# A change to a kernel

A Trainium2 kernel in raw Bass. Each change is traced through the code before it is run; then its result is given, and at the end why.

## The inputs

From the reference program:

~~~python
D_MODEL = 1024
BATCH = 1
SEQ = 512
DEPTH = 2
GRID_W = 64
CTX_LEN = 256
EPS = 1e-6
ROPE_BASE = 10000.0
QBLK = 128
GQA_HEADS = 4
GQA_KV_HEADS = 2
GQA_GROUP = GQA_HEADS // GQA_KV_HEADS
GQA_DIM = 64
NA_HEADS = 4
NA_DIM = 64
NA_WIN_ROWS = 8
NA_WIN_COLS = 16
DIFF_HEADS = 4
DIFF_QK_DIM = 32
DIFF_V_DIM = 64
MLA_HEADS = 4
MLA_NOPE = 64
MLA_ROPE = 32
MLA_V = 64
MLA_Q_LORA = 192
MLA_KV_LORA = 128
MIX_WIDTH = GQA_HEADS * GQA_DIM + NA_HEADS * NA_DIM + DIFF_HEADS * DIFF_V_DIM + MLA_HEADS * MLA_V
IN_SPLITS = (
    GQA_HEADS * GQA_DIM, GQA_KV_HEADS * GQA_DIM, GQA_KV_HEADS * GQA_DIM,
    NA_HEADS * NA_DIM, NA_HEADS * NA_DIM, NA_HEADS * NA_DIM,
    DIFF_HEADS * 2 * DIFF_QK_DIM, DIFF_HEADS * 2 * DIFF_QK_DIM, DIFF_HEADS * DIFF_V_DIM,
    MLA_Q_LORA, MLA_KV_LORA, MLA_ROPE,
)
IN_COLS = sum(IN_SPLITS)
N_EXPERTS = 16
MOE_GROUPS = 4
EXPERTS_PER_GROUP = N_EXPERTS // MOE_GROUPS
MOE_TOPK_GROUPS = 1
MOE_TOPK = 2
D_EXPERT = 256
D_SHARED = 256
~~~

The reference program's inputs, by name, type and shape:

~~~text
x: float32 [1, 512, 1024]
c: float32 [1, 1024]
ctx: float32 [1, 256, 1024]
c_ctx: float32 [1024]
w_mod: float32 [2, 1024, 6144]
b_mod: float32 [2, 6144]
norm_mix: float32 [2, 1024]
norm_ffn: float32 [2, 1024]
w_in: float32 [2, 1024, 2400]
w_out: float32 [2, 1024, 1024]
gqa_q_norm: float32 [2, 64]
gqa_k_norm: float32 [2, 64]
na_rel_bias: float32 [2, 4, 15, 31]
diff_lq1: float32 [2, 32]
diff_lk1: float32 [2, 32]
diff_lq2: float32 [2, 32]
diff_lk2: float32 [2, 32]
diff_subln: float32 [2, 64]
mla_q_norm: float32 [2, 192]
mla_w_q_up: float32 [2, 192, 384]
mla_kv_norm: float32 [2, 128]
mla_w_kv_up: float32 [2, 128, 512]
router_w: float32 [1024, 16]
router_b: float32 [16]
moe_w_gate: float32 [2, 16, 1024, 256]
moe_w_up: float32 [2, 16, 1024, 256]
moe_w_down: float32 [2, 16, 256, 1024]
shared_w_gate: float32 [2, 1024, 256]
shared_w_up: float32 [2, 1024, 256]
shared_w_down: float32 [2, 256, 1024]
final_norm: float32 [1024]
~~~

## The kernel

This version passes the check below. Parts that the changes do not touch are left out, as marked.

~~~python
import math
from contextlib import ExitStack
import numpy as np
import concourse.bass as bass
from concourse import mybir
ALU = mybir.AluOpType
ACT = mybir.ActivationFunctionType
AX = mybir.AxisListType
F32 = mybir.dt.float32
BF16 = mybir.dt.bfloat16
I32 = mybir.dt.int32
U32 = mybir.dt.uint32
P = 128
D = 1024
DEPTH = 2
SEQ = 512
CTX = 256
NTOK = SEQ + CTX
T = NTOK // P
TL = SEQ // P
TC = CTX // P
KT = D // P
GRID_W = 64
GRID_H = SEQ // GRID_W
EPS = 1e-6
IN_COLS = 2400
MCH = 512
NMCH = 6 * D // MCH
NE = 16
NG = 4
DE = 256
BIG = 1e30
TOPK = 2
ALONE = (1, 0)
NBK = [-(-((TOPK * n + NE * (P - 1)) // P - a) // 2) * 2 + a for n, a in zip((NTOK, SEQ), ALONE)]
# ... lines 36 to 38 left out
PANELS = [[(2048, 352)], [(1024, 256), (1792, 256)], [(0, 512)], [(1280, 512)], [(512, 512)]]
PANEL_W = [sum(w for _, w in runs) for runs in PANELS]
PANEL_SLOT = [1, 0, 1, 0, 1]
# ... lines 42 to 51 left out
def rounds_of(l):
    out = []
    for u in range(NTU + 4):
        for half in range(2):
            for kind, lag in LAGS[half]:
                if 0 <= u - lag < T and not (l and u - lag >= TL and kind in ("q", "mq")):
                    out.append((u, half, kind, u - lag))
# ... lines 59 to 61 left out
ROUND_NO = [{(kind, j): n for n, (_, _, kind, j) in enumerate(rounds)} for rounds in ROUNDS]
ROUND_V = [sum(kind == "q" for _, _, kind, _ in rounds) for rounds in ROUNDS]
ROUND_S = [len(rounds) - v for rounds, v in zip(ROUNDS, ROUND_V)]
MODS_AT = {3: 4, 6: 5, 9: 6}
FAR = 7
FAR_STEPS = {4: 8, 6: 9, 7: 10, 9: 11}
# ... lines 68 to 73 stand in the diff
HALF = NTOK // 2
SL_NK, SL_NQ, SL_AK, SL_AQ, SL_DK, SL_DQ, SL_MK, SL_MQ, NSL = 0, 2, 4, 5, 7, 9, 11, 14, 18
V_A, V_N, V_D, V_M, V_W = 0, 128, 384, 640, 896
NEAR_W = 32
NEAR_K = NEAR_W * GRID_H
NEAR_AT = 512 - NEAR_K
# ... lines 80 to 83 left out
STEPS = [("d", 0), ("g", 0), ("d", 1), ("n", 0), ("d", 2), ("m", 0), ("d", 3), ("n", 1), ("g", 1), ("m", 1)]
# ... lines 85 to 90 left out
CARRIERS = [("d", 3), ("m", 1)]
# ... lines 92 to 104 left out
    width = 0
# ... lines 106 to 116 left out
        half = rot // 2
# ... lines 118 to 130 left out
    for v, (t, first) in enumerate(NEAR):
# ... lines 132 to 156 left out
def program(nc, A, out):
    table, at = constants()
    cst_d = nc.inline_tensor(table, name="shape_constants").ap()
    dram = lambda n, s, d=F32: nc.dram_tensor(n, s, d, kind="Internal").ap()
    x_in = [A["tokens"]] + [dram(f"x_in{l}", (NTOK, D)) for l in range(1, DEPTH)]
# ... lines 162 to 164 left out
    REL_RUN = REL_D * GRID_H
# ... lines 166 to 170 left out
    with ExitStack() as ctx:
        sb = lambda n, s, d=F32: ctx.enter_context(nc.sbuf_tensor(n, s, d))
        pb = lambda n, s: ctx.enter_context(nc.psum_tensor(n, s, F32))
        sem = lambda n: ctx.enter_context(nc.semaphore(n))
        cst = sb("cst", [P, table.shape[1]])
        C = lambda n: cst[:, at[n][0]:at[n][1]]
        ident, ones = C("ident"), C("ones")
# ... lines 178 to 182 left out
        modcol = sb("modcol", [P, 2, 2, KT])
# ... lines 184 to 221 left out
        hT = take(KT, NTOK)
# ... lines 223 to 231 left out
        panel = [slot[PANEL_SLOT[p]][:, :, 0:PANEL_W[p]] for p in range(len(PANELS))]
# ... lines 233 to 237 left out
        UM = [take(352) for _ in range(T)]
        UG = [take(384) for _ in range(3)]
# ... lines 240 to 249 left out
        UD = [take(512) for _ in range(2)]
        stD = [stM[b][:, 0:512] for b in range(2)]
        take = region(VALS_START)
        x_first = xt + [take(D) for _ in range(T - 2)]
        assert take.at[0] <= QKV_END
        take = region(WIN_END)
        mod_row0, mod_norm0 = take(NMCH, MODQ), take(4, MODQ)
# ... lines 257 to 277 left out
        def mod_norm_at(l, half):
            return (mod_norm1 if l and not half else mod_norm0)[:, 2 * half:2 * half + 2]
# ... lines 280 to 305 left out
        D_COPIES = 2 * 2 * 2
# ... lines 307 to 335 left out
        SW = DE + NE
# ... lines 337 to 360 left out
        score, selb, oh0, oh1, both, tmp16, tots, offs, posn = [take(T, NE) for _ in range(9)]
# ... lines 362 to 376 left out
        LATE_FIRST = 2
# ... lines 378 to 393 left out
        S0, S1, PT = pb("S0", [P, 1024]), pb("S1", [P, 1024]), pb("PT", [P, 1024])
        B6, B7 = pb("B6", [P, 512]), pb("B7", [P, 512])
        ubank = [S0[:, 0:512], S0[:, 512:1024], S1[:, 0:512], S1[:, 512:1024]]
        gbank = [B7, B6, S0[:, 0:512], S0[:, 512:1024], S1[:, 0:512], S1[:, 512:1024]]
        late_bank = [(PT[:, 0:512], PT[:, 512:1024]), (S0[:, 0:512], S0[:, 512:1024]), (B6[:, :], B7[:, :]), (S1[:, 0:512], S1[:, 512:1024])]
        rbank = [B7[:, :], PT[:, 0:512], PT[:, 512:1024]]
        consts_in, tables_in, cond_in = sem("consts_in"), sem("tables_in"), sem("cond_in")
        cs_ready = sem("cs_ready")
        zeros_set, rel_step = sem("zeros_set"), sem("rel_step")
        c_sum = sem("c_sum")
        late_hot_set, late_y, pool_y = sem("late_hot_set"), sem("late_y"), sem("pool_y")
# ... lines 405 to 413 stand in the diff
                 "xa_in", "scored", "neg_max", "exp_done", "rinv_ready", "comb_done", "p_tr", "pt_v", "pt_s", "pv_done", "o_v", "o_s",
                 "v_o", "d_stat", "d_rs", "rinv_wide", "d_fin", "op_mm", "res_mul", "x1_ready", "x1_sq",
# ... lines 416 to 421 left out
                 *[f"c_y_in{t}" for t in range(T)], "c_x_in", "v_c", "c_x3", "c_stored0", "c_stored1", "c_sq", "c_rs"]
        s = {n: sem(n) for n in NAMES}
        e_x_in = [[sem(f"e_x_in{b}_{l}") for b in range(2)] for l in range(DEPTH)]
# ... lines 425 to 430 stand in the diff
            return sum(ROUND_S[:l]) + len(kinds) - v, sum(ROUND_V[:l]) + v
        def wait_round(eng, l, r):
# ... lines 433 to 515 left out
        def _(sp):
            first = at["ident"][1]
            for l in range(DEPTH):
                g = lambda t: t + T * l
                def mod_rows(l, n0, n1, halves):
                    for r in range(2):
                        sp.dma_start(mod_rows_at(l, n0)[r:P:32, n0:n1], A["b_mod"][l].rearrange("(n q c) -> q n c", q=4, c=MODQ)[:, n0:n1]).then_inc(s["mod_rows_in"], 16)
                        for half in halves:
                            gain = A[("norm_mix", "norm_ffn")[half]][l]
                            sp.dma_start(mod_norm_at(l, half)[r:P:32], gain.rearrange("(n q c) -> q n c", q=4, c=MODQ)).then_inc(s["mod_rows_in"], 16)
                def mod_load(l, n, free):
                    if free:
                        sp.wait_ge(s["mod_mm"], free + NMCH * l)
                    src = A["w_mod"][l].rearrange("(p k) n -> p k n", k=KT)[:, :, span(n * MCH, MCH)]
                    sp.dma_start(mod_w[l][n], src).then_inc(s[f"mod_w_in{mod_in(l, n)[0]}"], 16)
                def mod_store(l):
                    sp.wait_ge(s["mod_row"], NMCH * l + FAR)
                    for r in range(2):
                        sp.dma_start(mod_d[l][r, 2 * D:FAR * MCH].rearrange("(n q c) -> q n c", q=4, c=MODQ),
                                     mod_row0[r:P:32, 4:FAR]).then_inc(s["mod_stored"], 16)
# ... lines 536 to 542 stand in the diff
                    sp.wait_ge(s["mod_stored"], 64 * (l + 1))
                def win_load(l, p, after=None):
                    if after is not None:
                        sp.wait_ge(s["u_mm"], UNIT0[l] + after)
                    w_in = A["w_in"][l].rearrange("(k p) n -> p k n", k=KT)
# ... lines 548 to 553 stand in the diff
                def gain_load(l):
                    for n, w in enumerate(("diff_lq1", "diff_lk1", "diff_lq2", "diff_lk2")):
                        sp.dma_start(lamb[:, n, :], A[w][l].partition_broadcast(P)).then_inc(s["lam_in"], 16)
                    for h in range(2):
                        sp.dma_start(subg[64 * h:64 * h + 64, :], A["diff_subln"][l].rearrange("(p o) -> p o", o=1)).then_inc(s["lam_in"], 16)
                    for h in range(6):
                        gain = A["gqa_q_norm"] if h < 4 else A["gqa_k_norm"]
                        sp.dma_start(gains[:, h, :], gain[l].partition_broadcast(P)).then_inc(s["wsmall_in"], 16)
                    sp.dma_start(lgain[:, 0:192], A["mla_q_norm"][l].partition_broadcast(P)).then_inc(s["wsmall_in"], 16)
                    sp.dma_start(lgain[:, 192:320], A["mla_kv_norm"][l].partition_broadcast(P)).then_inc(s["wsmall_in"], 16)
                def small_load(l):
# ... lines 565 to 580 stand in the diff
                    small_load(0)
                    sp.wait_ge(zeros_set, 3)
                    sp.dma_start(rel_d.rearrange("o (a c) -> (o a) c", a=P), relpad).then_inc(rel_step, 16)
                    for n in range(5, 7):
                        mod_load(0, n, n)
                    win_load(0, 2, T)
                    sp.wait_ge(rel_step, 16)
                    for qr in range(GRID_H):
                        dst = rel_d[0].rearrange("(q l d r) -> q l d r", q=GRID_H, l=DEPTH * 4, r=GRID_H)[qr, :, 16:47, :]
                        src = A["na_rel_bias"].rearrange("l h d r -> (l h) d r")[:, :, 7 - qr:15 - qr]
                        sp.dma_start(dst, src).then_inc(rel_step, 16)
                    mod_load(0, 7, 7)
# ... lines 593 to 597 left out
                else:
                    mod_rows(1, LATE, NMCH, (1,))
                    sp.wait_ge(s["xn_done"], 2 * T - 2)
# ... lines 601 to 776 left out
        def _(act):
            act.dma_start(csrc[:, 0, :], A["c"].rearrange("a (p k) -> (a p) k", k=KT)).then_inc(cond_in, 16)
            act.dma_start(csrc[:, 1, :], A["c_ctx"].rearrange("(p k) -> p k", k=KT)).then_inc(cond_in, 16)
            first = at["ident"][1]
            act.dma_start(cst[:, 0:first], cst_d[:, 0:first]).then_inc(consts_in, 16)
# ... lines 782 to 784 left out
            for r in range(2):
                act.dma_start(mod_row0[r:P:32], A["b_mod"][0].rearrange("(n q c) -> q n c", q=4, c=MODQ)).then_inc(s["mod_rows_in"], 16)
                for half in range(2):
                    gain = A[("norm_mix", "norm_ffn")[half]][0]
                    act.dma_start(mod_norm_at(0, half)[r:P:32], gain.rearrange("(n q c) -> q n c", q=4, c=MODQ)).then_inc(s["mod_rows_in"], 16)
            for l in range(DEPTH):
                g = lambda t: t + T * l
                def square(t):
# ... lines 793 to 809 stand in the diff
                    act.wait_ge(s["u_mm"], UNIT0[l] + u + 1)
                    bank = ubank[u % 4]
                    if p == 0:
                        c0 = 192 if ko else 0
                        ins = act.activation(UM[t][:, c0:352], bank[:, c0:352], ACT.Copy)
                    if p == 1:
# ... lines 816 to 819 left out
                        ins = act.activation(vals[:, t, V_N:V_N + 512], bank, ACT.Copy)
                    if p == 2:
# ... lines 822 to 825 left out
                        ins = act.activation(UG[t % 3][:, c0:384], bank[:, c0:384], ACT.Copy)
                    if p == 3:
# ... lines 828 to 832 left out
                        ins = act.activation(UD[t % 2][:, c0:512], bank[:, c0:512], ACT.Copy)
                    ins.then_inc(s["u_evac"], 1)
                def evac_nb(n):
# ... lines 836 to 840 left out
                    act.activation(to, nb_bank(n)[:, 0:c1 - c0], ACT.Copy, scale=1.0 if kind == "k" else 64 ** -0.5).then_inc(s["u_evac"], 1)
# ... lines 842 to 845 left out
                def evac_round(r, kind, j):
                    bank, here, ko = rbank[r % 3], slice(j * P, j * P + P), keys_only(l, j)
                    by_slot = lambda n: bank[:, 0:n * P].rearrange("p (n c) -> p n c", n=n)
                    act.wait_ge(s["round_tr"], ROUND0[l] + r + 1)
                    if kind == "lor":
                        if not ko:
                            act.activation(lorT[0:96, 0:2, :], bank[0:96, 0:256].rearrange("p (n c) -> p n c", n=2), ACT.Copy)
                        ins = act.activation(lorT[:, 2, :], bank[:, 256:384], ACT.Copy)
                    if kind == "kv":
                        k3 = bank.rearrange("p (h c) -> p h c", h=4)
                        act.activation(stM[j % 2][:, 0:256].rearrange("p (h c) -> p h c", h=4), k3[:, :, 0:64], ACT.Copy)
                        ins = act.activation(vals[:, j, V_M:V_M + 256].rearrange("p (h c) -> p h c", h=4), k3[:, :, 64:128], ACT.Copy)
                    if kind in ("mk", "mq"):
                        sl, n = (SL_MK, 3) if kind == "mk" else (SL_MQ, 4)
                        ins = act.activation(qk[:, sl:sl + n, here], by_slot(n), ACT.Copy)
                    if kind == "g":
                        n = 1 if ko else 3
                        ins = act.activation(qk[:, SL_AK:SL_AK + n, here], by_slot(n), ACT.Copy)
                    if kind == "d":
                        ins = act.activation(qk[:, SL_DK:SL_DK + 2, here], by_slot(2), ACT.Copy)
                        if not ko:
                            ins = act.activation(qk[:, SL_DQ:SL_DQ + 2, here], bank[:, 256:512].rearrange("p (n c) -> p n c", n=2), ACT.Copy, scale=32 ** -0.5)
# ... lines 868 to 879 stand in the diff
                    evac_rounds(u, 0)
                    evac_unit(u)
# ... lines 882 to 887 left out
                def exps(t, k):
                    nk, n = keys_of(t, STEPS[k][0]), NS * g(t) + k
                    for m in range(2):
# ... lines 891 to 894 left out
                        to, src = p_buffer(k, m)[:, 0:nk], (S0, S1)[m][:, c0:c0 + nk]
                        if in_halves(t, k):
                            to, src = to.rearrange("p (a c) -> p a c", a=2), halves_of((S0, S1)[m])
# ... lines 898 to 901 left out
                def out_product(t, k):
                    kind, i = STEPS[k]
                    nk = keys_of(t, kind)
                    width = nk + P * (kind != "d") + P * ((kind, i) in CARRIERS)
# ... lines 906 to 988 left out
        def _(pe):
            pe.wait_ge(cs_ready, 3)
            for l in range(DEPTH):
                g = lambda t: t + T * l
                def mod_product(l, n, bank):
                    which, count = mod_in(l, n)
                    pe.wait_ge(s[f"mod_w_in{which}"], count)
                    for k in range(KT):
                        for q in range(4):
                            mm = pe.matmul(bank[32 * q:32 * q + 32, 0:MODQ], cs[:, k, :], mod_w[l][n][:, k, q * MODQ:(q + 1) * MODQ],
                                           start=k == 0, stop=k == KT - 1)
                    mm.then_inc(s["mod_mm"], 1)
                def mod_sum(n, bank):
                    pe.wait_ge(s["mod_acc"], n - V_MODS[0] + 1)
                    for q in range(4):
# ... lines 1004 to 1018 stand in the diff
                    tr.then_inc(s["hT_tr"], 1)
                def idle_products(n=8, bank=S1):
# ... lines 1021 to 1035 stand in the diff
                            prep_round(r, kind, j)
                def prep_round(r, kind, j):
                    bank, ko = rbank[r % 3], keys_only(l, j)
                    if r >= 3:
                        wait_round(pe, l, r - 3)
                    if kind == "lor":
                        pe.wait_ge(s["lor_ready"], g(j) + 1)
                        if not ko:
                            pe.transpose(bank[0:96, 0:P], lor[j % 2][:, 0:96], ident)
                            pe.transpose(bank[0:96, P:2 * P], lor[j % 2][:, 96:192], ident)
                        pe.transpose(bank[:, 2 * P:3 * P], lor[j % 2][:, 192:320], ident).then_inc(s["round_tr"], 1)
                    if kind == "q":
                        wait_round(pe, l, ROUND_NO[l]["lor", j])
                        for k in range(2):
                            mm = pe.matmul(bank[:, 0:384], lorT[0:96, k, :], wqu[0:96, k, :], start=k == 0, stop=k == 1)
                        mm.then_inc(s["round_tr"], 1)
                    if kind == "kv":
                        wait_round(pe, l, ROUND_NO[l]["lor", j])
                        pe.matmul(bank, lorT[:, 2, :], wkvu, start=True, stop=True).then_inc(s["round_tr"], 1)
                    def copies(src, n, width):
                        for i in range(n):
                            tr = pe.transpose(bank[0:width, i * P:(i + 1) * P], src[:, i * width:(i + 1) * width], ident)
                        tr.then_inc(s["round_tr"], 1)
# ... lines 1059 to 1071 left out
                def unit(u):
                    p, t = divmod(u, T)
                    c0 = (192, 0, 256, 256)[p] if keys_only(l, t) else 0
# ... lines 1075 to 1083 stand in the diff
                        pe.wait_ge(s["u_evac"], UNIT0[l] + u - 3)
                    for half in range(2):
                        for k in range(4 * half, 4 * half + 4):
                            mm = pe.matmul(ubank[u % 4][:, c0:PANEL_W[p]], hT[:, k, t * P:(t + 1) * P], panel[p][:, k, c0:],
                                           start=k == 0, stop=k == KT - 1)
                        if half:
                            mm.then_inc(s["u_mm"], 1)
                        if not half and u + 1 < T:
                            transpose_x(u + 1)
                        if mod is not None and not half:
                            pe.wait_ge(s["mod_row"], NMCH * l + mod)
# ... lines 1095 to 1099 left out
                def nb_unit(n):
                    kind, i, c0, c1 = NB_UNITS[l][n]
                    if n == 0:
                        pe.wait_ge(s["win_in"][4], 16 * len(PANELS[4]) * (l + 1))
                    pe.wait_ge(s["u_evac"], UNIT0[l] + NTU + (n - 3 if n < NB_AHEAD else min(n, 6)))
                    if n == 6:
                        pe.wait_ge(s["mod_row"], NMCH * l + FAR_STEPS[4] + 1)
# ... lines 1107 to 1113 left out
                for u in range(NTU):
                    if u == 7:
                        pe.wait_ge(s["wsmall_in"], 16 * 10 * (l + 1))
# ... lines 1117 to 1122 left out
                def score(t, k):
# ... lines 1124 to 1126 left out
                    cols = slice(t * P, t * P + P)
                    r0 = 64 * (i % 2)
                    if kind == "d":
                        maps = [(slice(r0 + 32 * m, r0 + 32 * m + 32), SL_DK + i // 2, SL_DQ + i // 2) for m in range(2)]
                    if kind == "g":
                        maps = [(slice(64 * m, 64 * m + 64), SL_AK, SL_AQ + i) for m in range(2)]
                    if kind == "n":
                        maps = [(slice(64 * m, 64 * m + 64), SL_NK + i, SL_NQ + i) for m in range(2)]
                    if kind == "m":
                        maps = [(slice(64 * m, 64 * m + 64), SL_MK + i, SL_MQ + i) for m in range(2)]
                    to = NEAR_AT if near else 0
# ... lines 1138 to 1144 stand in the diff
                        pe.wait_ge(s["u_evac"], UNIT0[l] + NTU + NB_FOR[i])
                    if k in (5, 9):
                        pe.wait_ge(s["o_s"], S_JOBS * g(t) + (1 if k == 5 else 2))
                        pe.matmul(S0[:, STAT_AT:STAT_AT + 2], dSq, C("mean64"), start=True, stop=True)
                    if on_four(t, k):
                        for m in range(2):
                            rows, ks, qs = maps[m]
                            pe.matmul((S0, S1)[m][:, 0:HALF], qk[rows, qs, cols], qk[rows, ks, 0:HALF], start=True, stop=True)
                        for m in range(2):
                            rows = slice(64 - r0 + 32 * m, 96 - r0 + 32 * m)
                            mm = pe.matmul((S0, S1)[m][:, 512:512 + HALF], d_queries[i // 2][rows, cols], d_keys[i // 2][rows, :], start=True, stop=True)
                        mm.then_inc(s["scored"], 2)
                        return
                    if kind == "m":
                        parts = [(0, HALF, 0), (HALF, NTOK, 512)] if t < TL else [(SEQ, NTOK, 0)]
                        for c0, c1, to in parts:
                            for m in range(2):
                                rows, ks, qs = maps[m]
                                pe.matmul((S0, S1)[m][:, to:to + c1 - c0], qk[rows, qs, cols], qk[rows, ks, c0:c1], start=True, stop=False)
                        for n_, (c0, c1, to) in enumerate(parts):
                            for m in range(2):
                                rows = slice(64 * m + 32 * n_, 64 * m + 32 * n_ + 32)
                                mm = pe.matmul((S0, S1)[m][:, to:to + c1 - c0], qk[rows, SL_MQ + 2 + i, cols], qk[rows, SL_MK + 2, c0:c1], start=False, stop=True)
                        mm.then_inc(s["scored"], 2)
# ... lines 1169 to 1200 left out
                def values(t, job):
# ... lines 1202 to 1216 left out
                    for j in range(nk // P):
# ... lines 1218 to 1221 left out
                        for m in range(2):
                            mm = pe.matmul(B6[64 * m:64 * m + 64, 0:P], rows[:, 64 * m:64 * m + 64],
                                           bufs[m][:, j * P:j * P + P], start=j == 0, stop=j == nk // P - 1)
                    mm.then_inc(s["pv_done"], 1)
                def out_piece(t, piece):
                    c, at_ = divmod(piece, KT)
                    j = CHUNK_ORDER[at_]
                    if at_ == 0 and c and t == tiles_of(l) - 1:
                        pe.wait_ge(s["o_v"], V_JOBS * (g(t) + 1))
                        pe.wait_ge(s["o_s"], S_JOBS * (g(t) + 1))
                    elif at_ == 0:
                        pe.wait_ge(s["res_mul"], 2 * g(t) + c)
                    if c == 0:
                        kind, i = [job for job in CHUNK if CHUNK[job] == j][0]
                        if kind == "c":
                            pe.wait_ge(s["d_fin"], FINALS * g(t) + i + 1)
# ... lines 1238 to 1244 stand in the diff
                pe.wait_ge(s["mod_row"], NMCH * l + FAR)
                mod_product(l, FAR, B6)
                pe.wait_ge(s["u_evac"], UNIT0[l] + NTU + NB_AHEAD)
                wait_all_rounds(pe, l)
                nt = tiles_of(l)
                for n in range(NS * nt + 3):
# ... lines 1251 to 1253 left out
                    if n == NS:
                        pe.wait_ge(s["u_evac"], UNIT0[l + 1])
                        pe.wait_ge(s["wout_in"], 48 * (l + 1))
                        pe.wait_ge(s["mod_row"], NMCH * (l + 1))
# ... lines 1258 to 1505 left out
                    pool.tensor_tensor(rstd[:, t:t + 1], meansq[:, t:t + 1], halfs[:, 0:1], ALU.pow).then_inc(s["rstd_ready"], 1)
# ... lines 1507 to 1639 left out
        def _(dve):
            dve.memset(cs[:, :, :], 0.0).then_inc(cs_ready, 1)
            dve.memset(mod_row0, 0.0).then_inc(zeros_set, 1)
# ... lines 1643 to 1651 left out
                dve.tensor_tensor(cs[:, :, r], csrc[:, r, :], ctmp[:, r, :], ALU.mult).then_inc(cs_ready, 1)
            for l in range(DEPTH):
                g = lambda t: t + T * l
# ... lines 1655 to 1677 stand in the diff
                    n = (2, 8)[half]
# ... lines 1679 to 1697 stand in the diff
                        which, count = mod_in(1, n)
                        dve.wait_ge(s[f"mod_w_in{which}"], count)
                        ins = dve.tensor_scalar(acc, w, cs[:, k, 0:1], None, ALU.mult)
                    else:
                        ins = dve.scalar_tensor_tensor(acc, w, cs[:, k, 0:1], acc, ALU.mult, ALU.add)
                    if k == KT - 1:
                        ins.then_inc(s["mod_acc"], 1)
                    else:
                        prep_ch.done(ins).sync()
# ... lines 1707 to 1781 left out
                def diff_apply(t):
                    b = t % 2
                    dve.wait_ge(s["u_evac"], UNIT0[l] + 3 * T + t + 1)
# ... lines 1785 to 1788 left out
                    for half in range(1 if keys_only(l, t) else 2):
                        src = UD[b][:, 256 - 256 * half:512 - 256 * half]
                        rope(prep_ch, heads_of(src, 8), t, 32, 8, [(0, 8, heads_of(stD[b][:, 256 * half:256 * half + 256], 8))])
                        prep_ch.sync()
                    dve.sem_inc(s["d_ready"], 1)
# ... lines 1794 to 1807 stand in the diff
                    if u == 5:
                        dve.wait_ge(tables_in, 16 * (l + 1))
# ... lines 1810 to 2285 left out
                def c_late(t):
                    dve.wait_ge(s["v_c"], Y_SUMS[0] * l + TOPK * (t + 1) - (t == TL - 1))
                    for c in range(2):
                        dve.wait_ge(late_y, 2 * (late_tiles[0] * l + t) + c + 1)
                        ins = dve.tensor_tensor(x3[t][:, c * 512:(c + 1) * 512], late_bank[t][c], x3[t][:, c * 512:(c + 1) * 512], ALU.add)
# ... lines 2291 to 2297 stand in the diff
                if l < DEPTH - 1:
                    c_late(0)
                    c_late(1)
                    normalise(1, 0)
                    for t in range(nt):
                        evac_hT(1, t)
                        if t + 2 < nt:
                            c_first(t + 2)
                        if t + 1 < nt:
                            normalise(1, t + 1)
# ... lines 2308 to 2330 left out
    arrays, A = {}, {}
# ... lines 2332 to 2337 left out
        A[name] = nc.dram_tensor(f"in_{name}", a.shape, mybir.dt.from_np(a.dtype), kind="ExternalInput").ap()
# ... lines 2339 to 2342 left out
~~~

## The check

Each version is built for the chip and then run in the instruction-level simulator with its race detector on. The run must end, and the outputs must be finite and agree with the reference within bounds. A version can fail by a data race, a semaphore race, a deadlock, NaN or inf, wrong values, a read of memory that it has not written, or a refusal by the build. The simulator fills memory that was never written with NaN and refuses most reads of bytes that still belong to an earlier tile.

## Change 1, to the kernel above

~~~diff
--- before.py
+++ after.py
@@ -68,6 +68,8 @@
 MODQ = MCH // 4
 LATE = 4
 EVAC_S = 4
+SPLIT = 4
+FIRST_CHUNKS = (0, 2, 1, 3)
 MODS_LATE = {9: 4, 12: 5, 17: 6}
 V_MODS = range(4, 7)
 V_MOD_AT = {u: [(V_MODS[(2 * (u - 3) + i) // KT], (2 * (u - 3) + i) % KT) for i in range(2)] for u in range(3, 3 + KT * len(V_MODS) // 2)}
@@ -405,9 +407,9 @@
         last_d, last_y = sem("last_d"), sem("last_y")
         copies_in = sem("copies_in")
         wout_late_in = sem("wout_late_in")
-        X_IN = ["x_in0", "x_in1"] + ["x_rest_in"] * (T - 2)
+        X_IN = [f"x_in{t}" for t in range(SPLIT)] + ["x_rest_in"] * (T - SPLIT)
         NAMES = ["mod_w_in0", "mod_w_in1", "mod_w_in2", "mod_w_in3", "mod_rows_in", "mod_mm", "mod_row", "mod_gain", "mod_stored",
-                 "mod_tr", "modcol_set", "wsmall_in", *sorted(set(X_IN)), "ssq", "rstd_ready", "xn_done", "hT_tr", "hT_evac", "hT_evac_v", "u_mm", "u_evac",
+                 "mod_tr", "modcol_set", "wsmall_in", "x_in0", "x_in1", "x_rest_in", "ssq", "rstd_ready", "xn_done", "hT_tr", "hT_evac", "hT_evac_v", "u_mm", "u_evac",
                  "m_stats", "m_r", "lor_ready", "k_ready", "k_copied", "g_stats", "g_r", "g_ready", "d_ready",
                  "round_tr", "round_s", "round_v", "v_prep", "pool_step",
                  "bias_in", "lam_in", "bias_ready", "wout_in", "vec_in", "small_exp", "v_lam",
@@ -425,6 +427,7 @@
         x_piece_in = [sem(f"x_piece_in{a}") for a in range(3)] + [e_x_in[1][0]]
         e_stored = [[sem(f"e_stored{b}_{l}") for b in range(2)] for l in range(DEPTH)]
         s["win_in"] = [sem(f"win_in{p}") for p in range(len(PANELS))]
+        s["x_in2"], s["x_in3"], first_half_in = wout_late_in, copies_in, s["c_x_in"]
         def rounds_done(l, r):
             kinds = [kind for _, _, kind, _ in ROUNDS[l][:r + 1]]
             v = sum(kind == "q" for kind in kinds)
@@ -536,7 +539,7 @@
                     sp.wait_ge(s["mod_stored"], 64 * l + 32)
                 def far_store(l):
                     sp.wait_ge(s["mod_row"], NMCH * (l + 1))
-                    sp.wait_ge(s["mod_gain"], 2 * l + 2)
+                    sp.wait_ge(s["mod_gain"], 2 * l + 3)
                     for r in range(2):
                         sp.dma_start(mod_d[l][r, FAR * MCH:6 * D].rearrange("(n q c) -> q n c", q=4, c=MODQ),
                                      far_row[r:P:32]).then_inc(s["mod_stored"], 16)
@@ -548,6 +551,12 @@
                     at_ = 0
                     for first, width in PANELS[p]:
                         sp.dma_start(panel[p][:, :, at_:at_ + width], w_in[:, :, first:first + width]).then_inc(s["win_in"][p], 16)
+                        at_ += width
+                def first_panel_load(ks, landed):
+                    w_in = A["w_in"][0].rearrange("(k p) n -> p k n", k=KT)
+                    at_ = 0
+                    for first, width in PANELS[0]:
+                        sp.dma_start(panel[0][:, ks, at_:at_ + width], w_in[:, ks, first:first + width]).then_inc(landed, 16)
                         at_ += width
                 def x_load(t):
                     sp.dma_start(x_first[t], x_in[0][t * P:(t + 1) * P, :]).then_inc(s[X_IN[t]], 16)
@@ -565,16 +574,19 @@
                     sp.dma_start(wqu[0:96], A["mla_w_q_up"][l].rearrange("(k p) n -> p k n", p=96)).then_inc(s["wsmall_in"], 16)
                     sp.dma_start(wkvu, A["mla_w_kv_up"][l]).then_inc(s["wsmall_in"], 16)
                 if l == 0:
-                    for n in range(2):
-                        mod_load(0, n, 0)
+                    mod_load(0, 0, 0)
                     x_load(0)
-                    for n in range(2, 4):
-                        mod_load(0, n, 0)
+                    mod_load(0, 2, 0)
                     x_load(1)
-                    win_load(0, 0)
-                    for t in range(2, T):
+                    first_panel_load(slice(0, KT // 2), first_half_in)
+                    x_load(2)
+                    mod_load(0, 1, 0)
+                    x_load(3)
+                    mod_load(0, 3, 0)
+                    first_panel_load(slice(KT // 2, KT), s["win_in"][0])
+                    for t in range(SPLIT, T):
                         x_load(t)
-                    mod_load(0, 4, 2)
+                    mod_load(0, 4, 3)
                     win_load(0, 1)
                     sp.dma_start(cst[:, first:], cst_d[:, first:]).then_inc(tables_in, 16)
                     gain_load(0)
@@ -793,17 +805,25 @@
                     if l:
                         act.wait_ge(s["c_x3"], t + 1)
                     else:
-                        act.wait_ge(s[X_IN[t]], 16 if t < 2 else 16 * (T - 2))
+                        act.wait_ge(s[X_IN[t]], 16 if t < SPLIT else 16 * (T - SPLIT))
                     if t:
                         act.wait_ge(s["ssq"], g(t))
                     act.activation(junk, x3[t] if l else x_first[t], ACT.Square, scale=D ** -0.5,
                                    accum_out=sumsq[:, t:t + 1]).then_inc(s["ssq"], 1)
-                def evac_hT(t):
-                    act.wait_ge(s["hT_tr"], g(t) + 1)
-                    for j in range(EVAC_S):
-                        ins = act.activation(hT[:, j, t * P:(t + 1) * P], PT[:, j * P:(j + 1) * P], ACT.Identity,
+                def hT_columns(t, js, at_):
+                    for j in js:
+                        ins = act.activation(hT[:, j, t * P:(t + 1) * P], PT[:, at_(j) * P:at_(j) * P + P], ACT.Identity,
                                              bias=modcol[:, int(t >= TL), 0, j:j + 1], scale=modcol[:, int(t >= TL), 1, j:j + 1])
                     ins.then_inc(s["hT_evac"], 1)
+                def evac_first_half(t):
+                    act.wait_ge(s["hT_tr"], t + 1)
+                    hT_columns(t, range(0, 2), lambda j: j)
+                def evac_hT(t):
+                    act.wait_ge(s["hT_tr"], SPLIT + g(t) + 1)
+                    if l == 0 and t < SPLIT:
+                        hT_columns(t, range(4, 6), lambda j: j - 4)
+                    else:
+                        hT_columns(t, range(EVAC_S), lambda j: j)
                 def evac_unit(u):
                     p, t = divmod(u, T)
                     here, ko = slice(t * P, t * P + P), keys_only(l, t)
@@ -868,12 +888,20 @@
                     ins.then_inc(s["round_s"], 1)
                 square(0)
                 square(1)
-                act.wait_ge(s["modcol_set"], l + 1)
+                if l == 0:
+                    act.wait_ge(s["modcol_set"], 1)
+                    evac_first_half(0)
+                    square(2)
+                    evac_first_half(1)
+                    evac_first_half(2)
+                    square(3)
+                    evac_first_half(3)
+                act.wait_ge(s["modcol_set"], l + 2)
                 evac_hT(0)
                 for u in range(NTU):
                     if u == 0 and l == 0:
                         evac_hT(1)
-                    if u + 2 < T:
+                    if u + 2 < T and (l or u + 2 >= SPLIT):
                         square(u + 2)
                     if u + 1 < T and (u or l):
                         evac_hT(u + 1)
@@ -1004,15 +1032,40 @@
                         mm = pe.matmul(bank[32 * q:32 * q + 32, 0:MODQ], ones[:, 0:32], mod_acc[n][:, q * MODQ:(q + 1) * MODQ], start=True, stop=True)
                     mm.then_inc(s["mod_mm"], 1)
                 def mod_turn(l, bank):
-                    pe.wait_ge(s["mod_gain"], 2 * l + 1)
+                    pe.wait_ge(s["mod_gain"], 2 * l + 2)
                     for n in range(4):
                         tr = pe.transpose(bank[:, n * MODQ:(n + 1) * MODQ], mod_rows_at(l, n)[:, n, :], ident)
                     tr.then_inc(s["mod_tr"], 1)
+                def mod_turn_half(half, bank):
+                    pe.wait_ge(s["mod_gain"], half + 1)
+                    for i, n in enumerate((half, 2 + half)):
+                        tr = pe.transpose(bank[:, i * MODQ:(i + 1) * MODQ], mod_row0[:, n, :], ident)
+                    tr.then_inc(s["mod_tr"], 1)
+                def transpose_x_half(t, half):
+                    pe.wait_ge(s["xn_done"], t + 1)
+                    before = SPLIT * half + t
+                    if before:
+                        pe.wait_ge(s["hT_evac"], before)
+                        pe.wait_ge(s["hT_evac_v"], before)
+                    xs = x_first[t].rearrange("p (k n) -> p k n", k=KT)
+                    for j in range(4):
+                        to = j + 2 * (j // 2)
+                        tr = pe.transpose(PT[:, to * P:(to + 1) * P], xs[:, 4 * half + j, :], ident)
+                    tr.then_inc(s["hT_tr"], 1)
+                def unit_half(t, half, ks):
+                    pe.wait_ge(s["hT_evac"], SPLIT * half + t + 1)
+                    pe.wait_ge(s["hT_evac_v"], SPLIT * half + t + 1)
+                    if t == 0:
+                        pe.wait_ge((first_half_in, s["win_in"][0])[half], 16 * len(PANELS[0]))
+                    for k in ks:
+                        mm = pe.matmul(ubank[t][:, 0:PANEL_W[0]], hT[:, k, t * P:(t + 1) * P], panel[0][:, k, :], start=k == 0, stop=k == KT - 1)
+                    if k == KT - 1:
+                        mm.then_inc(s["u_mm"], 1)
                 def transpose_x(t):
                     pe.wait_ge(s["xn_done"], g(t) + 1)
                     if t:
-                        pe.wait_ge(s["hT_evac"], g(t))
-                        pe.wait_ge(s["hT_evac_v"], g(t))
+                        pe.wait_ge(s["hT_evac"], SPLIT + g(t))
+                        pe.wait_ge(s["hT_evac_v"], SPLIT + g(t))
                     xs = (xt[t % 2] if l else x_first[t]).rearrange("p (k n) -> p k n", k=KT)
                     for j in range(KT):
                         tr = pe.transpose(PT[:, j * P:(j + 1) * P], xs[:, j, :], ident)
@@ -1021,15 +1074,24 @@
                     for _ in range(n):
                         pe.matmul(bank[0:32, 0:32 * KT], cs[:, 0, :], cs.rearrange("p k x -> p (k x)"), start=True, stop=True)
                 if l == 0:
-                    for n in range(4):
-                        if n >= 2:
-                            pe.wait_ge(s["mod_row"], n - 1)
-                            idle_products(6)
-                        if n == 3:
-                            pe.wait_ge(consts_in, 16)
-                            transpose_x(0)
-                        mod_product(0, n, (B6, B7)[n % 2])
-                    mod_turn(0, S0)
+                    mod_product(0, 0, B6)
+                    pe.wait_ge(consts_in, 16)
+                    transpose_x_half(0, 0)
+                    idle_products(6)
+                    mod_product(0, 2, B7)
+                    mod_turn_half(0, S0)
+                    for t in range(SPLIT):
+                        if t == SPLIT - 1:
+                            pe.wait_ge(s["mod_row"], 1)
+                            mod_product(0, 1, B6)
+                        unit_half(t, 0, (0, 1))
+                        if t + 1 < SPLIT:
+                            transpose_x_half(t + 1, 0)
+                        unit_half(t, 0, (2, 3))
+                    pe.wait_ge(s["mod_row"], 2)
+                    mod_product(0, 3, B7)
+                    transpose_x_half(0, 1)
+                    mod_turn_half(1, B6[:, 2 * MODQ:4 * MODQ])
                 def prep_rounds(u, half):
                     for r, (ur, hr, kind, j) in enumerate(ROUNDS[l]):
                         if (ur, hr) == (u, half):
@@ -1075,9 +1137,19 @@
                     mod = (MODS_LATE if l else MODS_AT).get(u)
                     if l and u == 0:
                         idle_products(3)
+                    if l == 0 and u < SPLIT:
+                        if u < SPLIT - 1:
+                            transpose_x_half(u + 1, 1)
+                        else:
+                            transpose_x(u + 1)
+                        unit_half(u, 1, range(KT // 2, KT))
+                        if mod is not None:
+                            pe.wait_ge(s["mod_row"], mod)
+                            mod_product(0, mod, B6)
+                        return
                     if p == 0:
-                        pe.wait_ge(s["hT_evac"], g(t) + 1)
-                        pe.wait_ge(s["hT_evac_v"], g(t) + 1)
+                        pe.wait_ge(s["hT_evac"], SPLIT + g(t) + 1)
+                        pe.wait_ge(s["hT_evac_v"], SPLIT + g(t) + 1)
                     if t == 0:
                         pe.wait_ge(s["win_in"][p], 16 * len(PANELS[p]) * (l + 1))
                     if u >= 4:
@@ -1138,7 +1210,7 @@
                     chunks = ((NEAR_K, nk), (0, NEAR_K)) if near else [(c0, min(c0 + 512, nk)) for c0 in range(0, nk, 512)]
                     order = [(ch, m) for ch in chunks for m in range(2)]
                     if n == NS * g(0) + FOUR_FROM:
-                        pe.wait_ge(copies_in, 16 * (2 + D_COPIES) * (l + 1))
+                        pe.wait_ge(copies_in, 16 + 16 * (2 + D_COPIES) * (l + 1))
                     if n:
                         pe.wait_ge(s["exp_done"], 2 * n)
                     if t == 0 and kind == "n":
@@ -1238,7 +1310,7 @@
                         else:
                             pe.wait_ge(s["o_v"], V_JOBS * g(t) + V_JOB_NO[kind, i] + 1)
                     if t == 0 and c == 0 and j >= 4:
-                        pe.wait_ge(wout_late_in, 16 * (l + 1))
+                        pe.wait_ge(wout_late_in, 16 + 16 * (l + 1))
                     mm = pe.matmul(out_bank(l, t, c), OT[t % 2][:, j, :], wout[:, j, c * 512:(c + 1) * 512], start=at_ == 0, stop=at_ == KT - 1)
                     if at_ == KT - 1:
                         mm.then_inc(s["op_mm"], 1)
@@ -1655,23 +1727,33 @@
                 def normalise(l, t):
                     dve.wait_ge(s["rstd_ready"], t + T * l + 1)
                     if l and t >= 2:
-                        dve.wait_ge(s["hT_tr"], T * l + t - 1)
+                        dve.wait_ge(s["hT_tr"], SPLIT + T * l + t - 1)
                     src, to = (x3[t], xt[t % 2]) if l else (x_first[t], x_first[t])
                     dve.tensor_scalar(to, src, rstd[:, t:t + 1], None, ALU.mult).then_inc(s["xn_done"], 1)
                 def evac_hT(l, t):
-                    dve.wait_ge(s["hT_tr"], t + T * l + 1)
+                    dve.wait_ge(s["hT_tr"], SPLIT + t + T * l + 1)
                     if t == 0:
-                        dve.wait_ge(s["modcol_set"], l + 1)
+                        dve.wait_ge(s["modcol_set"], l + 2)
+                    if l == 0 and t < SPLIT:
+                        hT_columns(t, range(6, KT), lambda j: j - 2)
+                    else:
+                        hT_columns(t, range(EVAC_S, KT), lambda j: j)
+                def hT_columns(t, js, at_):
                     mods = modcol[:, int(t >= TL), :, :]
-                    for j in range(EVAC_S, KT):
-                        ins = dve.tensor_scalar(hT[:, j, t * P:(t + 1) * P], PT[:, j * P:(j + 1) * P], mods[:, 1, j:j + 1], mods[:, 0, j:j + 1], ALU.mult, ALU.add)
+                    for j in js:
+                        ins = dve.tensor_scalar(hT[:, j, t * P:(t + 1) * P], PT[:, at_(j) * P:at_(j) * P + P], mods[:, 1, j:j + 1], mods[:, 0, j:j + 1], ALU.mult, ALU.add)
                     ins.then_inc(s["hT_evac_v"], 1)
+                def evac_first_half(t):
+                    dve.wait_ge(s["hT_tr"], t + 1)
+                    if t == 0:
+                        dve.wait_ge(s["modcol_set"], 1)
+                    hT_columns(t, range(2, 4), lambda j: j + 2)
                 def mod_row(l, n, bank):
                     if n == 0:
                         dve.wait_ge(s["mod_rows_in"], 16 * (10 if l else 6))
                     if l and n == LATE:
                         dve.wait_ge(s["mod_rows_in"], 16 * 14)
-                    dve.wait_ge(s["mod_mm"], n + 1 + NMCH * l)
+                    dve.wait_ge(s["mod_mm"], (FIRST_CHUNKS.index(n) if l == 0 and n < 4 else n) + 1 + NMCH * l)
                     row = far_row[:, n - FAR, :] if n >= FAR else mod_rows_at(l, n)[:, n, :]
                     dve.tensor_tensor(row, bank[:, 0:MODQ], row, ALU.add).then_inc(s["mod_row"], 1)
                 def mod_gain(l, half):
@@ -1679,19 +1761,34 @@
                     dve.wait_ge(s["mod_row"], n + 2 + NMCH * l)
                     a = far_row[:, 8 - FAR:10 - FAR, :] if half else mod_rows_at(l, n)[:, n:n + 2, :]
                     dve.scalar_tensor_tensor(a, a, 1.0, far_norm if half else mod_norm_at(l, half), ALU.add, ALU.mult).then_inc(s["mod_gain"], 1)
+                def mod_gain_half(half):
+                    n = 2 + half
+                    dve.wait_ge(s["mod_row"], 2 + 2 * half)
+                    a = mod_row0[:, n:n + 1, :]
+                    dve.scalar_tensor_tensor(a, a, 1.0, mod_norm_at(0, 0)[:, half:half + 1], ALU.add, ALU.mult).then_inc(s["mod_gain"], 1)
+                def modcol_half(half, bank):
+                    dve.wait_ge(s["mod_tr"], half + 1)
+                    src = bank[:, 0:2 * MODQ].rearrange("p (w k x) -> p w k x", w=2, x=32)[:, :, :, 0:2]
+                    dve.tensor_copy(modcol.rearrange("p r w k -> p w k r")[:, :, 4 * half:4 * half + 4, :], src).then_inc(s["modcol_set"], 1)
                 def modcol_of(l, bank):
-                    dve.wait_ge(s["mod_tr"], l + 1)
+                    dve.wait_ge(s["mod_tr"], l + 2)
                     src = bank[:, 0:4 * MODQ].rearrange("p (w k x) -> p w k x", w=2, x=32)[:, :, :, 0:2]
                     dve.tensor_copy(modcol.rearrange("p r w k -> p w k r"), src).then_inc(s["modcol_set"], 1)
                 if l == 0:
-                    for n in range(4):
-                        if n == 3:
-                            normalise(0, 0)
-                        mod_row(0, n, (B6, B7)[n % 2])
-                    mod_gain(0, 0)
-                    modcol_of(0, S0)
+                    mod_row(0, 0, B6)
+                    normalise(0, 0)
+                    mod_row(0, 2, B7)
+                    mod_gain_half(0)
+                    modcol_half(0, S0)
+                    evac_first_half(0)
+                    for t in range(1, SPLIT):
+                        normalise(0, t)
+                        evac_first_half(t)
+                    mod_row(0, 1, B6)
+                    mod_row(0, 3, B7)
+                    mod_gain_half(1)
+                    modcol_half(1, B6[:, 2 * MODQ:4 * MODQ])
                     evac_hT(0, 0)
-                    normalise(0, 1)
                 def mod_part(n, k):
                     acc, w = mod_acc[n], mod_w[1][n][:, k, :]
                     if k == 0:
@@ -1794,14 +1891,14 @@
                 for u in range(NTU + 2):
                     if l == 0 and u == 0:
                         evac_hT(0, 1)
-                    if l == 0 and u + 2 < T:
+                    if l == 0 and SPLIT <= u + 2 < T:
                         normalise(0, u + 2)
                     if l == 0 and 1 <= u < T - 1:
                         evac_hT(0, u + 1)
                     mods = MODS_LATE if l else MODS_AT
                     if u in mods:
                         if mods[u] == FAR - 1:
-                            dve.wait_ge(s["hT_tr"], T * (l + 1))
+                            dve.wait_ge(s["hT_tr"], SPLIT + T * (l + 1))
                             prep_ch.done(dve.tensor_copy(far_row, mod_row0[:, FAR:NMCH, :]))
                             prep_ch.done(dve.tensor_copy(far_norm, mod_norm_at(l, 1))).sync()
                         mod_row(l, mods[u], B6[:, :])
@@ -2291,7 +2388,7 @@
                     ins.then_inc(c_sum if l else s["c_x3"], 1)
                 def c_final(t):
                     if t == 0:
-                        dve.wait_ge(s["c_x_in"], 16)
+                        dve.wait_ge(s["c_x_in"], 16 * len(PANELS[0]) + 16)
                     dve.wait_ge(s["c_rs"], t + 1)
                     for c0, c1 in [(0, D)] if t < TL - 1 else [(0, 512), (512, D)]:
                         dve.scalar_tensor_tensor(x3[t][:, c0:c1], x3[t][:, c0:c1], last_rs[:, t:t + 1], fgain[:, c0:c1], ALU.mult, ALU.mult).then_inc(s["c_x3"], 1)
~~~

### Trace

1. The hunks in order:
 - Constants: SPLIT=4, FIRST_CHUNKS=(0,2,1,3).
 - Semaphores: x_in2 and x_in3 alias wout_late_in and copies_in; first_half_in aliases c_x_in.
 - SP: far_store threshold; panel 0 in two k-halves; loads reordered; chunk 4 waits for mod_mm 3.
 - ACT: squares 2 and 3 moved up; hT evacuated in halves for t<4.
 - PE: half transposes into PT, half units into ubank[0..3], half turns in S0 and in B6[:,256:512].
 - PE thresholds on hT_evac, mod_gain, copies_in and wout_late_in shifted.
 - DVE: half gains, half modcol and half evacuations; hT_tr, mod_tr and modcol_set shifted; c_final waits for 32.

2. Aliased semaphores. x_load(2) adds 16 to wout_late_in, and the out_piece wait is now 16+16(l+1): 32, then 48. x_load(3) adds 16 to copies_in, and that wait is 16+160(l+1). PANELS[0] has one run, so the first half panel adds 16 to c_x_in; PE waits for 16 and c_final for 32. Could a later DMA on these meet the early waits? The issuing lines are left out. Their data (output weights, late copies, the final load) is wanted much later, and no printed line shows them issued before square(2), square(3) or unit_half(0). No fault shown.

3. Chunk order. PE runs chunks 0,2,1,3, with mod_mm 1,2,3,4. DVE waits index(n)+1: chunk 0→1, 2→2, 1→3, 3→4. B6 is rewritten by chunk 1 after mod_row≥1, and B7 by chunk 3 after mod_row≥2. DVE adds rows in the order 0,2,1,3, so those counts name the right readers. SP's chunk 4 waits for mod_mm≥3, by when 0, 2 and 1 are all done; the old value 2 covered 0 and 1. Any buffer the old wait released is released here too. SP has by then issued all four chunks, both panel halves and every x tile, so nothing PE needs for its third product sits behind that wait.

4. Gains and turns. mod_gain_half(0) waits for mod_row 2 and changes row 2 with norm column 0; half 1 waits for 4 and changes row 3 with norm column 1. mod_turn_half(h) transposes rows h and 2+h into columns 0:128 and 128:256. modcol_half reads w=2, k=4, x=32 (256 columns) and writes k 4h..4h+3. Feature block 4h+q is chunk h, quarter q, as in the old eight-k form. Values agree.

5. Gain counters. Layer 0 gives 1, 2, then the far gain 3; far_store waits 2l+3=3. Layer 1 gives 4 (mod_turn waits 2l+2=4) and 5 (far_store waits 5). mod_tr and modcol_set reach 2 in layer 0 and 3 in layer 1; the waits l+2 match.

6. PT layout. `to = j + 2 * (j // 2)` sends j=0..3 to columns 0,1,4,5. Half 0: ACT reads 0,1 for hT 0,1; DVE reads j+2=4,5 for hT 2,3. Half 1 sources 4..7: ACT j-4=0,1, DVE j-2=4,5. Each PT bank has one reader, so ACT and DVE do not meet in a bank. Rewrites wait for both evacuation counts at 4·half+t; transpose_x(4) waits for 8, transpose_x(5) for 9.

7. Could the prelude deadlock? DVE does row 0, normalise 0, row 2, gain, modcol, first half 0. PE transposes x0 after xn_done 1, multiplies chunk 2, turns, then unit_half(0) needs both evacs≥1. transpose_x_half(1,0) needs xn_done 2. ACT runs square 0, 1, first half 0, square 2, halves 1 and 2, square 3, half 3. normalise(2) needs square(2), which precedes half 1 on ACT. normalise(3) needs square(3), after half 2, whose transpose needs normalise(2) and both evacuation counts at 2, not normalise(3). After half 3, DVE takes chunk 1 (PE issued it before unit_half(3)) and chunk 3. PE issues chunk 3, transpose_x_half(0,1) (evac≥4), then waits for gain 2. No cycle. Pool's rstd order is partly left out.

8. Loop trips, layer 0. u=0: PE transposes half 1 of x1 (evac≥5), hT_tr=6; ACT and DVE evac_hT(1) wait for 4+1+1=6. u=1 gives 7, u=2 gives 8. u=3: transpose_x(4) makes 9, needing xn_done 5; normalise(0,4) runs on DVE at u=2 after square(4) on ACT at u=2. u=4 makes 10. Layer 1 t=0 waits for 4+6+1=11. normalise(1,t≥2) waits for 4+6+t-1, the transpose of t-2. The far copy waits for 10 in layer 0. All agree.

9. Open accumulation groups. unit_half(t,0) starts at k=0 and stops short; k=4..7 follow later. A start in the same bank would clear has_written. ubank[0..3] are four separate banks. idle_products(6) writes S1 before any unit; mod_turn_half(0) writes S0 before unit 0; the second turn goes to B6, and chunks go to B6 and B7. The printed idle_products(3) needs l. No start intrudes, and the sums survive.

10. S0 reuse: modcol_half(0) reads S0 on DVE, and unit_half(0) writes it only after hT_evac≥1, which ACT gives after modcol_set≥1. B6: modcol_half(1) reads 256:512; chunk 4 writes B6 at u=3, after PE waited for hT_evac≥5, which ACT gives after modcol_set≥2. Both bank conflicts are excluded. modcol k 4..7 is written after PE saw hT_evac≥4, so it does not overlap the first-half reads.

11. Early `return` in unit for u<4: does it skip round preparation in the left-out lines? rbank[1] and rbank[2] are PT, with no wait for r<3, while x transposes use PT until u=4. So rounds 1 and 2 belong at u≥5, and round 0 (lor) most likely at u≥4. LAGS is unseen; a smaller lor lag would strand ACT. The chunk product at u=3 is kept. u_mm increments once per unit at k=7. ubank needs no u_evac before u=4.

12. x_first tiles 2..5 lie over vals. Their last read is still the transpose at unit u-1, as before, so vals writes gain no earlier overlap. x_rest_in takes two loads, and the wait is 16·2=32, the full count. The Trainium skill's DMA page says only the full count proves landing; every new early wait uses a full 16 on a semaphore with one DMA in flight, or 32 for two.

13. Weighing: every printed count closes. The riskiest access is the split accumulation in ubank[0..3] with PT reused between halves, closed by the wait on `before = SPLIT * half + t` and by separate banks. Residual risk lies in left-out waits on the aliased or shifted semaphores and in LAGS. The forecast is a pass.

Verdict before the run: it passes the check (chance of passing: 80 in 100).

### Result

The version passed the check. It also gave the right result on a Trainium2 chip.

## Why change 1 passed

A near version failed with a data race:

~~~text
PsumBankConflict: PSUM bank conflict (core 0): Activation READ(PT) and the earlier DVE READ(PT) both use PSUM bank 4, partitions 0-31, and nothing orders them: the earlier instruction is DVE instruction #15 and engine Activation is only synchronized with DVE instructions through #13.
[cut]
~~~

From that version to this one (the hunks that bear on the fault; 2 others are left out):

~~~diff
--- before.py
+++ after.py
@@ -818,9 +818,9 @@
                 def evac_first_half(t):
                     act.wait_ge(s["hT_tr"], t + 1)
-                    hT_columns(t, range(0, 2), lambda j: 4 * (t % 2) + j)
+                    hT_columns(t, range(0, 2), lambda j: j)
                 def evac_hT(t):
                     act.wait_ge(s["hT_tr"], SPLIT + g(t) + 1)
                     if l == 0 and t < SPLIT:
-                        hT_columns(t, range(4, 6), lambda j: 4 * (t % 2) + j - 4)
+                        hT_columns(t, range(4, 6), lambda j: j - 4)
                     else:
                         hT_columns(t, range(EVAC_S), lambda j: j)
@@ -1044,11 +1044,12 @@
                 def transpose_x_half(t, half):
                     pe.wait_ge(s["xn_done"], t + 1)
-                    before = SPLIT * half + t - 1
-                    if before > 0:
+                    before = SPLIT * half + t
+                    if before:
                         pe.wait_ge(s["hT_evac"], before)
                         pe.wait_ge(s["hT_evac_v"], before)
                     xs = x_first[t].rearrange("p (k n) -> p k n", k=KT)
                     for j in range(4):
-                        tr = pe.transpose(PT[:, (4 * (t % 2) + j) * P:(4 * (t % 2) + j + 1) * P], xs[:, 4 * half + j, :], ident)
+                        to = j + 2 * (j // 2)
+                        tr = pe.transpose(PT[:, to * P:(to + 1) * P], xs[:, 4 * half + j, :], ident)
                     tr.then_inc(s["hT_tr"], 1)
                 def unit_half(t, half, ks):
@@ -1738,5 +1736,5 @@
                         dve.wait_ge(s["modcol_set"], l + 2)
                     if l == 0 and t < SPLIT:
-                        hT_columns(t, range(6, KT), lambda j: 4 * (t % 2) + j - 4)
+                        hT_columns(t, range(6, KT), lambda j: j - 2)
                     else:
                         hT_columns(t, range(EVAC_S, KT), lambda j: j)
@@ -1750,5 +1748,5 @@
                     if t == 0:
                         dve.wait_ge(s["modcol_set"], 1)
-                    hT_columns(t, range(2, 4), lambda j: 4 * (t % 2) + j)
+                    hT_columns(t, range(2, 4), lambda j: j + 2)
                 def mod_row(l, n, bank):
                     if n == 0:
~~~

The easiest place to break is the drain of a half-transposed tile from PT. ACT and DVE start on the same `hT_tr` count, and nothing orders one against the other.

In the near version, tile t's four blocks sat at `4 * (t % 2) + j`, all in one bank. ACT read the first two and DVE the last two. By the allocation S0, S1, PT at two banks each, PT is banks 4 and 5, so an even tile lay wholly in bank 4. The message reports this: an Activation READ(PT) and DVE instruction #15, also READ(PT), both in bank 4 with nothing ordering them. The printed part does not name the tile; it is likely an even one of the first-half drains.

The Trainium skill's PSUM page states the rule: two engines may not be in one bank and quadrant at once, two reads included, and different columns do not help.

`to = j + 2 * (j // 2)` now places blocks at columns 0, 1, 4 and 5. ACT reads bank 4 through `lambda j: j` and `j - 4`. DVE reads bank 5 through `j + 2` and `j - 2`.

Each half-transposed tile now takes two blocks in each bank, so the two-tile ping-pong is gone. `before = SPLIT * half + t`, waited on in both `hT_evac` and `hT_evac_v`, keeps PE from rewriting either bank before both readers have finished. The near version on a chip: not run.

The trace in hindsight. The forecast was right. Step 6 decided it: it mapped ACT to columns 0,1 and DVE to 4,5, stated that "Each PT bank has one reader", and closed the rewrite with both evacuation counts at 4·half+t. Recounted: `hT_tr` reaches 10 in layer 0, and the layer 1 waits start at 11; `mod_gain` runs 1, 2, 3, then 4, 5; the shared-semaphore waits are 32, then 48, for `wout_late_in`, and 16+160(l+1) for `copies_in`.

Step 2 rested on left-out lines that issue the later copies, step 7 partly on the unseen Pool order, and step 11 guessed at LAGS. The pass settles those doubts for this run.

To carry over. When a PSUM drain shared by ACT and DVE is re-tiled into smaller pieces, map each piece to its 2 KiB bank and check that the two engines never read the same bank on the same wait, and that the rewriting engine waits for both.
